# Hybrid attention, SSD and convolution trunk with Strassen projections and final norm

A Trainium2 kernel in Tile, and a series of changes to it. Each change is traced through the code, then its result is given.

The kernel normalises x, projects it with split high and low F32R products, runs four branches (differential attention, windowed attention, SSD and convolution), gates and merges them, and adds the output projection to x before a final row norm. The gate and value projections ("h", 8 groups and 1) and the output projection ("m", 2 groups) use a Strassen-style scheme in `strassen`: "s1" products fill up to eight PSUM tiles, and "s2" products then add onto `ba`, `bd` and `bb` (in a first group "s0" products make `ba` beforehand, and "s2" adds onto `bd` and `bb`). Weight pieces are loaded by `nc.sync`, split by ScalarE and VectorE, and taken from `seq` in order by `next_piece`, which makes them up to `PLA` = 6 keys ahead. In the output phase `residual` adds PSUM results into row tiles, sums squares into `fs` and `ls`, and parks the first group's rows in the DRAM tile `res_d` until `load_rest` fetches them. Tile supplies every semaphore wait, and pool slots bound how far work runs ahead.

## The inputs

The reference program's inputs, by name, type and shape:

~~~text
x: float32 [1, 512, 2048]
norm_w: float32 [1, 2048]
w_in: float32 [1, 2048, 20496]
diff_lambda: float32 [1, 4, 64]
diff_subln_w: float32 [1, 128]
swa_sinks: float32 [1, 16]
ssd_conv_w: float32 [1, 4, 1536]
ssd_conv_b: float32 [1, 1536]
ssd_dt_bias: float32 [1, 16]
ssd_a_log: float32 [1, 16]
ssd_d: float32 [1, 16]
ssd_norm_w: float32 [1, 1024]
conf_conv_w: float32 [1, 31, 1024]
conf_conv_b: float32 [1, 1024]
conf_ln_w: float32 [1, 1024]
conf_ln_b: float32 [1, 1024]
w_branch: float32 [1, 4, 1024, 2048]
w_out: float32 [1, 2048, 2048]
rel_bias: float32 [32, 24]
final_norm_w: float32 [2048]
~~~

## The kernel

This version passes the check below. Parts that the changes do not touch are left out, as marked.

~~~python
import math
from contextlib import ExitStack
import numpy as np
import concourse.bass as bass
import concourse.tile as tile
from concourse import mybir
from concourse._compat import with_exitstack
from concourse.masks import make_identity, make_upper_triangular
F32 = mybir.dt.float32
F32R = mybir.dt.float32r
AF = mybir.ActivationFunctionType
ALU = mybir.AluOpType
AX = mybir.AxisListType
PSUM = bass.MemoryType.PSUM
DRAM = bass.MemoryType.DRAM
P = 128
S = 512
D = 2048
NT = S // P
KT = D // P
BW = 1024
NB = BW // P
EPS = 1e-6
BIG = -1e30
LAM_INIT = 0.8 - 0.6 * math.exp(-0.3 * 0)
AQ, AK, AV, AG = 0, 1024, 2048, 3072
BQ, BK, BV, BG = 4096, 5120, 5376, 5632
CX, CB, CC = 6656, 7680, 7936
CDT, CZ = 8192, 8208
DV, DGT, DG = 9232, 10256, 11280
MG = 12304
N_IN = MG + 4 * D
KH = KT // 2
NGATE = 4 * D // (2 * S)
NGROUP = NGATE + 1
BRANCHES = (2, 3, 0, 1)
EARLY = (CB, CC, CB + P, CC + P, CX, CX + P)
PLA = 6
TCKW = {"schedule_with_timeline_sim": True}
def rest(st, gi):
    return (1, 2) if gi == 0 else (2, 0, 1) if (st, gi) == ("h", NGROUP - 1) else (0, 1, 2)
def build_sequence():
    seq = []
    def proj(col):
        for half in range(2):
            seq.append(("p", col, half))
# ... lines 47 to 49 left out
    def first_products(st):
        for r in range(2):
            for kp in range(KH // 2):
                seq.append(("s0", st, r, kp))
    def groups(st, n):
        for gi in range(n):
            for k in range(KH):
                seq.append(("s1", st, gi, k))
            for r in rest(st, gi):
                for kp in range(KH // 2):
                    seq.append(("s2", st, gi, r, kp))
# ... lines 61 to 97 left out
def hybrid_trunk(ctx, tc, x, norm_w, w_in, diff_lambda, diff_subln_w, swa_sinks, ssd_conv_w,
# ... lines 99 to 101 left out
    V, A, G, T = nc.vector, nc.scalar, nc.gpsimd, nc.tensor
    pools = {}
    def open_pool(name, bufs=1, side="left", **kw):
        pools[name] = tc.tile_pool(name=name, bufs=bufs, side=side, reuse_waits="tile", **kw)
        return pools[name].__enter__()
    def close_pool(*names):
        for name in names:
            pools.pop(name).__exit__(None, None, None)
    const = ctx.enter_context(tc.tile_pool(name="const", bufs=1, side="left"))
    sp = ctx.enter_context(tc.tile_pool(name="sp", bufs=4, side="left"))
    ps = ctx.enter_context(tc.tile_pool(name="ps", bufs=1, space=PSUM))
    dram = ctx.enter_context(tc.tile_pool(name="dram", bufs=1, space=DRAM))
# ... lines 114 to 117 left out
    def next_phase(name):
        if phase:
            close_pool(phase.pop())
        phase.append(name)
        return open_pool(name)
    def acc_tile():
        return ps.tile([P, S], F32, tag="acc", bufs=3, name="acc")
    def tr_tile():
        return ps.tile([P, S], F32, tag="tr", bufs=2, name="tr")
    def s_tile(m):
        return ps.tile([P, S], F32, tag=f"s{m}", name=f"s{m}")
    def o_tile():
        return ps.tile([P, S], F32, tag="o", name="o")
    def tmp(n=S):
        return tp.tile([P, S], F32, tag="t", name="t")[:, :n]
    def early(n=S):
        return tp.tile([P, 516], F32, tag="ev", name="ev")[:, :n]
    def keep(tag):
        return yp.tile([P, S], F32, tag=tag, name="keep_" + tag)
    def hold(dt=F32):
        return tp.tile([P, S], dt, tag="hd", bufs=6, name="hd")
    def split(src, hi, lo):
        A.copy(hi, src)
        V.tensor_tensor(lo, src, hi.bitcast(F32), op=ALU.subtract)
# ... lines 142 to 144 left out
    ident = const.tile([P, P], F32, name="ident")
    make_identity(nc, ident)
    mhalf = const.tile([P, 8], F32, name="mhalf")
    G.memset(mhalf, -0.5)
    tri = const.tile([P, P], F32, name="tri")
    ones = const.tile([P, P], F32, name="ones")
    rows = tmp(3 * P).rearrange("p (a b) -> p a b", a=3)
    def pow_rstd(dst, src, n, scale):
        u = sp.tile([P, 8], F32, tag="pw", name="pw")
        V.tensor_scalar(u[:, :n], src, scale, EPS, op0=ALU.mult, op1=ALU.add)
        G.tensor_tensor(dst, u[:, :n], mhalf[:, :n], op=ALU.pow)
    def row_of_tokens(cols4):
        pt = tr_tile()
        for t in range(NT):
            T.matmul(pt[:, t * P:(t + 1) * P], lhsT=cols4[:, t:t + 1].to_broadcast([P, P]), rhs=ident,
                     start=True, stop=True)
        return pt
# ... lines 162 to 171 left out
    def columns(st, gi):
        if st == "m":
            return gi * S, gi * S + 2 * S
        if gi == NGATE:
            return AV, AV + S
        c = MG + gi // 2 * D + gi % 2 * S
        return c, c + 2 * S
    def halves_of(sh, *srcs, tag="w"):
        hi = (wp if tag == "w" else mgw).tile(sh, F32R, tag=tag + "h", name="wh")
        lo = (wp if tag == "w" else mgw).tile(sh, F32R, tag=tag + "l", name="wl")
        if len(srcs) == 1:
            A.copy(hi, srcs[0])
            V.tensor_tensor(lo, srcs[0], hi.bitcast(F32), op=ALU.subtract)
        else:
            for j, src in enumerate(srcs):
                A.copy(hi[:, j], src)
            for j, src in enumerate(srcs):
                V.tensor_tensor(lo[:, j], src, hi[:, j].bitcast(F32), op=ALU.subtract)
        return hi, lo
    def strassen_piece(key):
# ... lines 192 to 195 left out
        if key[0] == "s1":
            k = key[3]
            if k % 2 == 0:
                y = mgw.tile(sh, F32, tag="vr", name="vr")
                nc.sync.dma_start(y, wv[:, KH + k:KH + k + 2, n2:n2 + S])
                t2s[st, gi, k // 2] = (mgt.tile(sh, F32, tag="t2", name="t2"), y)
            t2, y = t2s[st, gi, k // 2]
            x = wp.tile(sh, F32, tag="wr", name="wr")
# ... lines 204 to 217 left out
        if key[0] == "s0":
            x = wp.tile(sh, F32, tag="wr", name="wr")
            nc.sync.dma_start(x, wv[:, r * KH + 2 * kp:r * KH + 2 * kp + 2, n1:n1 + S])
            return halves_of(sh, x)
        if r == 1 and gi == 0:
            x = wp.tile(sh, F32, tag="wr", name="wr")
# ... lines 224 to 229 left out
        x = wp.tile(sh, F32, tag="wr", name="wr")
# ... lines 231 to 235 left out
    def make_piece(i):
# ... lines 237 to 248 left out
        raw = wp.tile(sh, F32, tag="wr", name="wr")
        nc.sync.dma_start(raw, src)
        hi = wp.tile(sh, F32R, tag="wh", name="wh")
        lo = wp.tile(sh, F32R, tag="wl", name="wl")
        A.copy(hi, raw)
        V.tensor_tensor(lo, raw, hi.bitcast(F32), op=ALU.subtract)
        pieces[i] = (hi, lo)
    def next_piece(key):
        i = state["used"]
        assert seq[i] == key, (seq[i], key)
        state["used"] += 1
        while state["made"] < min(len(seq), i + PLA + 1, state["limit"]):
            make_piece(state["made"])
            state["made"] += 1
        return pieces.pop(i)
    banks = [acc_tile, acc_tile, acc_tile, lambda: s_tile(0), lambda: s_tile(1), tr_tile, tr_tile, o_tile]
    nwc = const.tile([P, KT], F32, name="nwc")
# ... lines 266 to 268 left out
    hhq = [hp.tile([P, 4, S], F32R, tag="hh", name="hh") for _ in range(4)]
    hlq = [hp.tile([P, 4, S], F32R, tag="hl", name="hl") for _ in range(4)]
    hh = [hhq[k // 4][:, k % 4, :] for k in range(KT)]
    hl = [hlq[k // 4][:, k % 4, :] for k in range(KT)]
    ssq = const.tile([P, NT, 4], F32, name="ssq")
    rst = const.tile([P, NT], F32, name="rst")
    rb = const.tile([P, S], F32, name="rb")
    xv = x[0].rearrange("(t p) c -> p t c", p=P)
    xt = []
    def load_x(q):
        xq = []
        for a in range(2):
            xa = ph.tile([P, 2, S], F32, tag="x", bufs=8, name="xt")
            nc.sync.dma_start(xa, xv[:, 2 * a:2 * a + 2, q * S:(q + 1) * S])
            xq += [xa[:, 0], xa[:, 1]]
        xt.append(xq)
# ... lines 285 to 316 left out
    sst = const.tile([P, NT], F32, name="sst")
# ... lines 318 to 322 left out
    def bcast_row(ap, n, name):
        t = const.tile([P, n], F32, name=name)
        nc.sync.dma_start(t, bass.AP(ap.tensor, ap.offset, [[0, P], [1, n]]))
        return t
    VR = [("cb", ssd_conv_b, 12), ("fb", conf_conv_b, 8), ("lw", conf_ln_w, 8),
# ... lines 328 to 333 left out
    NV = base
# ... lines 335 to 337 left out
    cols = const.tile([P, NV + 248], F32, name="cols")
# ... lines 339 to 345 left out
    def col(nm, i):
        return cols[:, off[nm] + i:off[nm] + i + 1]
    def gemm(acc, keys, xs):
        n = 0
        last = len(keys) * 8 - 1
        for key in keys:
            wh, wl = next_piece(key)
            for k in range(8):
                xh, xl = xs[n]
                T.matmul(acc, lhsT=wh[:, k, :], rhs=xh, start=(n == 0), stop=False)
                T.matmul(acc, lhsT=wh[:, k, :], rhs=xl, start=False, stop=False)
                T.matmul(acc, lhsT=wl[:, k, :], rhs=xh, start=False, stop=(n == last))
                n += 1
    hx = list(zip(hh, hl))
    def proj(c, bank=None):
        acc = bank() if bank else acc_tile()
        gemm(acc, [("p", c, 0), ("p", c, 1)], hx)
        return acc
    gate_d = dram.tile([4, NT, P, D], F32, name="gate_d")
    val_d = dram.tile([NT, P, BW], F32, name="val_d")
    y_d = dram.tile([4, NB, P, S], F32, name="y_d")
    raw_d = dram.tile([len(EARLY), P, S], F32, name="raw_d")
    silu_d = dram.tile([3, NB, P, S], F32, name="silu_d")
    a21_d = dram.tile([2, KH // 2, P, 2, S // 2], F32R, name="a21_d")
    H2 = S // 2
    close_pool(phase.pop(), "tp")
    sab = open_pool("sab")
    mgw = open_pool("mgw", 2, "right")
    mgt = open_pool("mgt", 4, "right")
    mge = open_pool("mge", 3, "right")
    state["limit"] = first_up
    sums, aq = {}, {"h": (hhq, hlq)}
    for n in (1, 2, 3):
        sh, sl = (sab.tile([P, KH, H2], F32R, name=f"s{n}{o}") for o in "hl")
        for kp in range(KH // 2):
            sums["h", n, kp] = sh[:, 2 * kp:2 * kp + 2], sl[:, 2 * kp:2 * kp + 2]
    def put(hi, lo, src):
        A.copy(hi, src)
        V.tensor_tensor(lo, src, hi.bitcast(F32), op=ALU.subtract)
    def whole(dst, hi, lo):
        V.tensor_tensor(dst, hi.bitcast(F32), lo.bitcast(F32), op=ALU.add)
    def make_sums(kp):
        x1, x2 = ev_pair(), ev_pair()
        q, rows2 = kp // 2, slice(kp % 2 * 2, kp % 2 * 2 + 2)
        whole(x1, hhq[q][:, rows2], hlq[q][:, rows2])
        a11, a21, a22, s2 = x1[:, :, :H2], x1[:, :, H2:], x2[:, :, :H2], x2[:, :, H2:]
        whole(a22, hhq[q + 2][:, rows2, H2:], hlq[q + 2][:, rows2, H2:])
        V.tensor_tensor(a22, a21, a22, op=ALU.add)
        V.tensor_tensor(s2, a22, a11, op=ALU.subtract)
        V.tensor_tensor(a21, a11, a21, op=ALU.subtract)
        for n, src in ((2, s2), (3, a21), (1, a22)):
            put(*sums["h", n, kp], src)
    def make_s4(kp):
        x = ev_pair()
        q, rows2 = kp // 2, slice(kp % 2 * 2, kp % 2 * 2 + 2)
        for part, o in ((hhq, 0), (hlq, 1)):
            G.dma_start(a21_d[o, kp], part[q][:, rows2, H2:])
        whole(x[:, :, :H2], hhq[q + 2][:, rows2, :H2], hlq[q + 2][:, rows2, :H2])
        whole(x[:, :, H2:], *sums["h", 2, kp])
        V.tensor_tensor(x[:, :, :H2], x[:, :, :H2], x[:, :, H2:], op=ALU.subtract)
        put(hhq[q][:, rows2, H2:], hlq[q][:, rows2, H2:], x[:, :, :H2])
    def stat(st, n, k, t):
        if n == 4 and st == "h" or n == 3 and st == "m":
            return block(st, k, t, 1)
        c = slice(t * P, (t + 1) * P)
        if st == "m" and n < 3:
            c = slice((n - 1) * H2 + t * P, (n - 1) * H2 + (t + 1) * P)
            return [part[:, c] for part in sums["m", k]]
        return [part[:, k % 2, c] for part in sums[st, n, k // 2]]
    def block(st, k, t, half):
        c = slice(half * H2 + t * P, half * H2 + (t + 1) * P)
        return [part[k // 4][:, k % 4, c] for part in aq[st]]
    def mm3(acc, x, w, first, last):
        T.matmul(acc, lhsT=x[0], rhs=w[0], start=first, stop=False)
        T.matmul(acc, lhsT=x[0], rhs=w[1], start=False, stop=False)
        T.matmul(acc, lhsT=x[1], rhs=w[0], start=False, stop=last)
    def ev_pair():
        return mge.tile([P, 2, S], F32, tag="e", name="e")
    def gate_place(gi, half, right, a, last):
        d = a if a is not None and last else ev_pair()
        return [d[:, 0], d[:, 1]]
    def gate(gi, half, t, right, dst, a, bank, spare):
        tt = half * 2 + t
        src = bank
        if a is not None:
            V.tensor_tensor(dst, a, bank, op=ALU.add)
            src = dst
        if gi == NGATE:
            A.activation(dst, src, AF.Copy, scale=rst[:, tt:tt + 1])
            G.dma_start(val_d[tt][:, right * S:(right + 1) * S], dst)
            return
        n = gi % 2 * S + right * 2 * S
        A.activation(dst, src, AF.Sigmoid, scale=rst[:, tt:tt + 1])
        G.dma_start(gate_d[gi // 2, tt][:, n:n + S], dst)
    def early_proj(i, bank, dst):
        acc = proj(EARLY[i], bank) if bank else first[i]
        V.tensor_tensor(dst, acc, rb, op=ALU.mult)
        G.dma_start(raw_d[i], dst)
    def first_products(st, between):
        u2 = ev_pair()
        ba = [acc_tile(), acc_tile()]
        for r in range(2):
            for kp in range(KH // 2):
                wh, wl = next_piece(("s0", st, r, kp))
                for j in range(2):
                    k = 2 * kp + j
                    for t in range(2):
                        x = block(st, r * KH + k, t, 0)
                        for a, b in ((x[0], wh), (x[0], wl), (x[1], wh)):
                            T.matmul(ba[t], lhsT=a, rhs=b[:, j], start=(r == 0 and k == 0 and a is x[0] and b is wh),
                                     stop=(k == KH - 1 and a is x[1]), skip_group_check=True)
            if r == 0:
                for t in range(2):
                    A.copy(u2[:, t], ba[t])
        between(ba)
        return ba, u2
    def first_of_h(ba):
        make_sums(0)
        u = ev_pair()
        for t in range(2):
            gate(0, 0, t, 0, u[:, t], None, ba[t], None)
        for i in range(2, len(EARLY), 2):
            e = ev_pair()
            early_proj(i, o_tile, e[:, 0])
            early_proj(i + 1, tr_tile, e[:, 1])
            make_sums(i // 2)
        make_sums(3)
    def restore():
        for kp in range(KH // 2):
            for part, o in zip((hhq, hlq), range(2)):
                G.dma_start(part[kp // 2][:, kp % 2 * 2:kp % 2 * 2 + 2, H2:], a21_d[o, kp])
    def strassen(st, gi, place, finish, between, after_sums=None):
        if gi == 0:
            ba, u2 = first_products(st, between)
        else:
            ba = [acc_tile(), acc_tile()]
        bc = [s_tile(0), s_tile(1)]
        bd = [tr_tile(), tr_tile()]
        bb = [acc_tile(), o_tile()]
        limit = state["limit"]
        if gi == 0:
            state["limit"] = seq.index(("s2", st, 0, 1, 0)) + 2
        for k in range(KH):
            (xh, xl), (yh, yl) = next_piece(("s1", st, gi, k))
            ends = (k == 0, k == KH - 1)
            for bank, x, w in ((ba, lambda t: block(st, k, t, 0), (xh[0], xl[0])),
                               (bc, lambda t: stat(st, 2, k, t), (yh[:, 0], yl[:, 0])),
                               (bd, lambda t: stat(st, 3, k, t), (yh[:, 1], yl[:, 1])),
                               (bb, lambda t: stat(st, 1, k, t), (xh[1], xl[1]))):
                if w[0] is not None:
                    for t in range(2):
                        mm3(bank[t], x(t), w, *ends)
        if after_sums is not None:
            after_sums()
        if gi > 0:
            u2 = ev_pair()
            for t in range(2):
                A.copy(u2[:, t], ba[t])
        u3 = ev_pair()
        for t in range(2):
            V.tensor_tensor(u2[:, t], u2[:, t], bc[t], op=ALU.add)
        for t in range(2):
            V.tensor_tensor(u3[:, t], u2[:, t], bd[t], op=ALU.add)
        d = place(gi, 1, 1, u3, True)
        for t in range(2):
            finish(gi, 1, t, 1, d[t], u3[:, t], bb[t], bc[t])
        state["limit"] = limit
        for r in rest(st, gi):
            bank, a = (ba, bd, bb)[r], (u2 if r else None)
            d = place(gi, r % 2, r // 2, a, r == rest(st, gi)[-1])
            split_rows = (st, gi, r) == ("m", 1, 2)
            for kps in ([0], [1], [2, 3]) if split_rows else ([kp] for kp in range(KH // 2)):
                w = [next_piece(("s2", st, gi, r, kp)) for kp in kps]
                steps = [(i, j, t) for i in range(len(kps)) for j in range(2) for t in range(2)]
                for i, j, t in sorted(steps, key=lambda a: a[2]) if len(kps) > 1 else steps:
                    k, (wh, wl) = 2 * kps[i] + j, w[i]
                    x = stat(st, 4, k, t) if r == 2 else block(st, KH + k, t, r)
                    T.matmul(bank[t], lhsT=x[0], rhs=wh[:, j], start=False, stop=False, skip_group_check=True)
                    T.matmul(bank[t], lhsT=x[0], rhs=wl[:, j], start=False, stop=False, skip_group_check=True)
                    T.matmul(bank[t], lhsT=x[1], rhs=wh[:, j], start=False, stop=(k == KH - 1), skip_group_check=True)
            if (st, gi, r) == ("h", 0, 1):
                for kp in range(KH // 2):
                    make_s4(kp)
            if (st, gi) == ("h", NGROUP - 1) and r == 2:
                restore()
            for t in range(2):
                finish(gi, r % 2, t, r // 2, d[t], None if a is None else a[:, t], bank[t], bank[t])
    e = ev_pair()
    for i in range(2):
        early_proj(i, None, e[:, i])
    for gi in range(NGROUP):
        strassen("h", gi, gate_place, gate, first_of_h)
    close_pool("mge", "mgt", "mgw", "sab")
    yp = open_pool("yp", NB, "right")
    tp = open_pool("tp", 4, "right")
    ml = open_pool("ml", 2, "right")
    def silu_of(acc, dst):
        sg = early()
        V.tensor_tensor(dst, acc, rb, op=ALU.mult)
        A.activation(sg, dst, AF.Sigmoid)
        V.tensor_tensor(dst, dst, sg, op=ALU.mult)
    alog = bcast_row(ssd_a_log, 16, "alog")
    dtb = bcast_row(ssd_dt_bias, 16, "dtb")
    drow = bcast_row(ssd_d, 16, "drow")
    neg_a = const.tile([P, 16], F32, name="neg_a")
    dcol = const.tile([P, 8], F32, name="dcol")
    dt = const.tile([P, 4, 16], F32, name="dt")
    acum = const.tile([P, 64], F32, name="acum")
    cdec = const.tile([P, 4, 16], F32, name="cdec")
    sdec = const.tile([P, 4, 16], F32, name="sdec")
    acum_d = dram.tile([64, P], F32, name="acum_d")
    def load_dt():
        raw = early(KT * 16).rearrange("p (k c) -> p k c", k=KT)
        nc.sync.dma_start(raw, w_in_v[:, :, CDT:CDT + 16])
        w = ph.tile([P, KT, P], F32R, tag="se", bufs=2, name="dtw")
        A.copy(w[:, :, 0:16], raw)
        V.tensor_tensor(w[:, :, 16:32], raw, w[:, :, 0:16].bitcast(F32), op=ALU.subtract)
        A.copy(w[:, :, 32:P].rearrange("p k (c n) -> p k c n", n=16), raw.unsqueeze(2).to_broadcast([P, KT, 6, 16]))
        return w
    def do_dt(w):
        acc = acc_tile()
        for k in range(KT):
            T.matmul(acc, lhsT=w[:, k, :], rhs=hh[k], start=(k == 0), stop=False)
            T.matmul(acc, lhsT=w[:, k, :], rhs=hl[k], start=False, stop=(k == KT - 1))
        draw = tmp()
        V.tensor_tensor(draw[:32], acc[:32], rb[:32], op=ALU.mult)
# ... lines 572 to 575 left out
        lo = ph.tile([P, 64], F32, tag="d64", bufs=8, name="d64").rearrange("p (t c) -> p t c", t=NT)
        V.tensor_copy(lo, ptv[:, :, 16:32])
        v = ph.tile([P, 64], F32, tag="d64", bufs=8, name="d64").rearrange("p (t c) -> p t c", t=NT)
        V.tensor_tensor(v, ptv[:, :, 0:16], lo, op=ALU.add)
        V.tensor_tensor(v, v, dtb.unsqueeze(1).to_broadcast([P, NT, 16]), op=ALU.add)
        nabs = ph.tile([P, 64], F32, tag="d64", bufs=8, name="d64").rearrange("p (t c) -> p t c", t=NT)
        V.tensor_scalar(nabs, v, -1.0, None, op0=ALU.mult)
        V.tensor_tensor(nabs, nabs, v, op=ALU.min)
        u = ph.tile([P, 64], F32, tag="d64", bufs=8, name="d64").rearrange("p (t c) -> p t c", t=NT)
        A.activation(u, nabs, AF.Exp)
        den = ph.tile([P, 64], F32, tag="d64", bufs=8, name="d64").rearrange("p (t c) -> p t c", t=NT)
# ... lines 587 to 589 left out
        V.tensor_tensor(s1, u, den, op=ALU.mult)
        s2 = den
        V.tensor_tensor(s2, s1, s1, op=ALU.mult)
        pl = nabs
        V.tensor_scalar(pl, s2, 2.0 / 17, 2.0 / 15, op0=ALU.mult, op1=ALU.add)
        for n in (13, 11, 9, 7, 5, 3, 1):
            V.tensor_tensor(pl, pl, s2, op=ALU.mult)
            V.tensor_scalar(pl, pl, 2.0 / n, None, op0=ALU.add)
        V.tensor_tensor(pl, pl, s1, op=ALU.mult)
# ... lines 599 to 602 left out
        da = ph.tile([P, 64], F32, tag="d64", bufs=8, name="d64").rearrange("p (t c) -> p t c", t=NT)
        V.tensor_tensor(da, dt, neg_a.unsqueeze(1).to_broadcast([P, NT, 16]), op=ALU.mult)
        daf = da.rearrange("p t c -> p (t c)")
        pt = tr_tile()
        T.matmul(pt[:, 0:64], lhsT=tri, rhs=daf, start=True, stop=True)
        T.matmul(pt[:, 64:128], lhsT=ones, rhs=daf, start=True, stop=True)
        V.tensor_copy(acum, pt[:, 0:64])
        A.activation(cdec.rearrange("p t c -> p (t c)"), pt[:, 64:128], AF.Exp)
# ... lines 611 to 619 left out
        for hf in range(2):
            V.tensor_copy(dcol[hf * 64:(hf + 1) * 64, :], dv[hf * 64:(hf + 1) * 64, :, hf])
    def conv4(c0, ch, dst):
        pad = early(S + 3)
        G.memset(pad[:, 0:3], 0.0)
        if c0 in EARLY:
            G.dma_start(pad[:, 3:], raw_d[EARLY.index(c0)])
        else:
            V.tensor_tensor(pad[:, 3:], proj(c0), rb, op=ALU.mult)
# ... lines 629 to 633 left out
        A.activation(sg, c, AF.Sigmoid)
        V.tensor_tensor(dst, c, sg, op=ALU.mult)
    ph = next_phase("ssd")
    dtw = load_dt()
    for g in range(2):
        sz = []
        def gate_z():
            z = keep("yl")
            silu_of(proj(CZ + (g * 4 + len(sz)) * P), z)
            sz.append(z)
        bT, cT = hold(), hold()
        xT = []
# ... lines 646 to 660 left out
        xdt = ph.tile([P, NT, S], F32, tag="xdt", name="xdt")
        xdec = ph.tile([P, NT - 1, S], F32, tag="xdec", name="xdec")
# ... lines 663 to 679 left out
        pa = ml.tile([P, 2, S], F32, tag="ml", name="prev_a")
        pb = ml.tile([P, S], F32, tag="ml", name="prev_b")
# ... lines 682 to 695 left out
        for t in range(NT):
            se = ph.tile([P, 2, 8, P], F32, tag="se", bufs=2, name="se")
# ... lines 698 to 740 left out
        rs = sp.tile([P, 8], F32, tag="rs", name="rs")
# ... lines 742 to 747 left out
    def stored_silu(i, c, w):
        sg = hold()
        silu_of(proj(w + c * P), sg)
        G.dma_start(silu_d[i, c], sg)
# ... lines 752 to 760 left out
    csum = ph.tile([P, S], F32, tag="csum", name="csum")
    taps = []
    def run_taps(n):
        for _ in range(min(n, len(taps))):
            taps.pop(0)()
    def conv_taps(c, pad, y):
        def tap(j):
            w = cols[:, NV + j * 8 + c:NV + j * 8 + c + 1]
            if j == 0:
                V.tensor_scalar(y, pad[:, 0:S], w, col("fb", c), op0=ALU.mult, op1=ALU.add)
            else:
                V.scalar_tensor_tensor(y, pad[:, j:j + S], w, y, op0=ALU.mult, op1=ALU.add)
            if j == 30 and c == 0:
                G.tensor_copy(csum, y)
            elif j == 30:
                G.tensor_tensor(csum, csum, y, op=ALU.add)
        return [lambda j=j: tap(j) for j in range(31)]
    for c in range(NB):
# ... lines 779 to 781 left out
        pad = ph.tile([P, 544], F32, tag="pad", bufs=3, name="pad")[:, :S + 30]
# ... lines 783 to 812 left out
    rs = sp.tile([P, 8], F32, tag="rs", name="rs")
    pow_rstd(rs[:, :4], pt[:, :4], 4, 1.0 / BW)
    rd = row_of_tokens(rs)
    rbs = ph.tile([P, S], F32, tag="rbs", name="rbs")
# ... lines 817 to 819 left out
    for c in range(NB):
        sg = hold()
        G.dma_start(sg, silu_d[0, c])
        u = ph.tile([P, S], F32, tag="u", bufs=4, name="u")
        V.tensor_tensor(u, cv[c], rbs, op=ALU.mult)
        s2 = ph.tile([P, S], F32, tag="s2", bufs=4, name="s2")
# ... lines 826 to 831 left out
    rel = const.tile([P, 24], F32, name="rel")
    nc.sync.dma_start(rel[:32], rel_bias)
    nc.sync.dma_start(rel[32:34], ext)
    vec_d = dram.tile([24, 640], F32, name="vec_d")
# ... lines 836 to 844 left out
    def reversed_blocks(ap):
        (ps_, pn), (st, _) = ap.ap
        return bass.AP(ap.tensor, ap.offset + st * (P - 1), [[ps_, pn], [st * P, NT], [-st, P]])
    def blocks(ap):
        return ap.rearrange("p (t r) -> p t r", t=NT)
    def halves(m):
        return slice(m * 64, (m + 1) * 64), slice((1 - m) * 64, (2 - m) * 64)
    def queries(acc, at):
        qs = []
        for m in range(2):
# ... lines 855 to 859 left out
            t = ph.tile([P, S], F32R, tag="qs", bufs=4, name="qs")
# ... lines 861 to 864 left out
    def keys(k, kk, kl):
        for m in range(2):
            own, other = halves(m)
            A.copy(kk[m][own], k[own])
            G.tensor_scalar(kk[m][other], k[own], 1.0, None, op0=ALU.mult)
            V.tensor_tensor(kl[m][own], k[own], kk[m][own].bitcast(F32), op=ALU.subtract)
            A.copy(kl[m][other], kl[m][own].bitcast(F32))
    def scores(dst, qs, i, kk, kl, k0, n):
        q = qs[:, i * P:(i + 1) * P]
        T.matmul(dst[:, :n], lhsT=q, rhs=kk[:, k0:k0 + n], start=True, stop=False)
        T.matmul(dst[:, :n], lhsT=q, rhs=kl[:, k0:k0 + n], start=False, stop=True)
    def toeplitz(dst, head, start, n):
        G.dma_start(dst, bass.AP(vec_d.tensor, vec_d.offset + head * 640 + start, [[1, P], [1, n]]))
    dl = tmp(256)
# ... lines 879 to 882 left out
    l2 = const.tile([P, 2], F32, name="l2")
    V.tensor_reduce(l2, lp, axis=AX.X, op=ALU.add)
    A.activation(l2, l2, AF.Exp)
    nlam = const.tile([P, 1], F32, name="nlam")
    V.tensor_tensor(nlam, l2[:, 1:2], l2[:, 0:1], op=ALU.subtract)
    V.tensor_scalar(nlam, nlam, -LAM_INIT, None, op0=ALU.add)
    slw = const.tile([P, 1], F32, name="slw")
    V.tensor_scalar(slw, col("sl", 0), 1.0 - LAM_INIT, None, op0=ALU.mult)
    for h in range(8):
        tb = ph.tile([P, S], F32, tag="tb", bufs=2, name="tb")
# ... lines 893 to 902 left out
        ss = sp.tile([P, 8], F32, tag="ss", name="ss")
        for i in range(NT):
            n = (i + 1) * P
            mx = sp.tile([P, 2], F32, tag="mx", name="mx")
            sm = sp.tile([P, 2], F32, tag="sm", name="sm")
            pr = ph.tile([P, 2, S], F32, tag="pp", bufs=3, name="pr")[:, :, :n]
# ... lines 909 to 923 left out
            aT = ph.tile([P, S], F32, tag="aT", bufs=3, name="aT")
# ... lines 925 to 932 left out
        rs = sp.tile([P, 8], F32, tag="rs", name="rs")
# ... lines 934 to 944 left out
    for j in range(2):
        kk, kl = [yp.tile([P, S], F32R, tag="yh", name="kk") for _ in range(2)], [hold(F32R), hold(F32R)]
# ... lines 947 to 959 left out
    for j in range(8):
        tb = ph.tile([P, S], F32, tag="tb", bufs=2, name="tb")
# ... lines 962 to 973 left out
        for n in range(NT):
# ... lines 975 to 977 left out
            mx = sp.tile([P, 2], F32, tag="mx", name="mx")
            sm = sp.tile([P, 2], F32, tag="sm", name="sm")
            es = sp.tile([P, 2], F32, tag="es", name="es")
            p = ph.tile([P, S], F32, tag="pb", bufs=4, name="pb")
# ... lines 982 to 990 left out
            for m in range(2):
                pp = p[:, m * 256:m * 256 + nk]
                A.activation(pp, pp, AF.Exp, bias=mx[:, m:m + 1], accum_out=sm[:, m:m + 1])
            A.activation(es, es, AF.Exp)
            V.tensor_tensor(sm, sm, es, op=ALU.add)
# ... lines 996 to 1004 left out
            pT = ph.tile([P, S], F32, tag="aT", bufs=4, name="pT")
            A.copy(pT[:, :2 * nk], pt[:, :2 * nk])
            for m in range(2):
                for b in range(nb):
# ... lines 1009 to 1021 left out
    yq[1], yq[3] = open_pool("y1", 2), open_pool("y3", 2)
    gp = open_pool("gp", 2, "right")
    up = open_pool("up", 2, "right")
    sets = [[acc_tile, acc_tile, acc_tile, lambda: s_tile(0)], [lambda: s_tile(1), tr_tile, tr_tile, o_tile]]
    def load_y(bi):
        his = [yq[bi % 2].tile([P, 4, S], F32R, tag="y", name="yh") for _ in range(2)]
        los = [yq[2 + bi % 2].tile([P, 4, S], F32R, tag="y", name="yl") for _ in range(2)]
        for kp in range(NB // 2):
            raw = wp.tile([P, 2, S], F32, tag="wr", name="wr")
            nc.sync.dma_start(raw, y_d[BRANCHES[bi], 2 * kp:2 * kp + 2].rearrange("k p s -> p k s"))
            r = kp % 2 * 2
            split(raw, his[kp // 2][:, r:r + 2], los[kp // 2][:, r:r + 2])
        return his, los
# ... lines 1035 to 1037 left out
    def turn(nb, hi, lo, srcs):
        pt = sets[nb % 2][turned[0] % 4]()
        turned[0] += 1
        for i, src in enumerate(srcs):
            T.transpose(pt[:, i * P:(i + 1) * P], src, ident)
        put(hi, lo, pt)
    turned = [0]
    def merged_blocks(nb):
        mqh[nb] = (mx if nb > 1 else yq[0]).tile([P, 4, S], F32R, tag="mh" if nb > 1 else "y", name="mh")
        mql[nb] = (mx if nb > 1 else yq[2]).tile([P, 4, S], F32R, tag="ml" if nb > 1 else "y", name="ml")
        def part(m, c):
            return m[:, c * P:(c + 1) * P]
        own = [merged[t, nb] for t in range(NT)]
        if nb < 2:
            s3 = []
            for t in range(2):
                u = up.tile([P, S], F32, tag="u", name="u")
                V.tensor_tensor(u, own[t], own[2 + t], op=ALU.subtract)
                s3.append(u)
        for c in range(4):
            turn(nb, mqh[nb][:, c], mql[nb][:, c], [part(m, c) for m in (own[:2] + s3 if nb < 2 else own)])
        if nb < 2:
            return
# ... lines 1061 to 1064 left out
        for c in range(4):
            pair = [mp.tile([P, S], F32R, tag="m", name="sm") for _ in range(2)]
            sums["m", (nb - 2) * 4 + c] = pair
            turn(nb, *pair, [part(left[i], c) for i in (2, 3, 0, 1)])
        for t in range(2):
            V.tensor_tensor(own[t], own[t], left[t], op=ALU.subtract)
        for c in (0, 2):
            pair = [mp.tile([P, 2, S // 2], F32R, tag="m", name="sm") for _ in range(2)]
            sums["m", 4, (nb - 2) * 2 + c // 2] = pair
            turn(nb, *(o.rearrange("p j t -> p (j t)") for o in pair), [part(own[t], c + j) for j in range(2) for t in range(2)])
    ys = load_y(0)
    state["limit"] = first_m
    for bi, br in enumerate(BRANCHES):
        for nb in range(4):
            gt = gp.tile([P, NT, S], F32, tag="g", name="gt")
            G.dma_start(gt, gate_d[br, :, :, nb * S:(nb + 1) * S].rearrange("t p n -> p t n"))
            if nb == 1 and bi < 3:
                ys_next = load_y(bi + 1)
            accs = [bank() for bank in sets[nb % 2]]
            for k2 in range(NB // 2):
                wh, wl = next_piece(("u", br, nb, k2))
                for j in range(2):
                    k = 2 * k2 + j
                    for t in range(NT):
                        c = slice(t * P, (t + 1) * P)
                        mm3(accs[t], (ys[0][k // 4][:, k % 4, c], ys[1][k // 4][:, k % 4, c]),
                            (wh[:, j], wl[:, j]), k == 0, k == NB - 1)
            for t in range(NT):
                if bi == 0:
                    merged[t, nb] = mp.tile([P, S], F32, tag="m", name="m")
                    V.tensor_tensor(merged[t, nb], accs[t], gt[:, t], op=ALU.mult)
                else:
                    u = up.tile([P, S], F32, tag="u", name="u")
# ... lines 1098 to 1103 left out
    close_pool("up", "gp", "y3", "y1")
    mge = open_pool("mge", 3, "right")
    mgt = open_pool("mgt", 4, "right")
    mgw = open_pool("mgw", 2, "right")
    state["limit"] = len(seq)
    fs = const.tile([P, NT, 4], F32, name="fs")
    res_d = dram.tile([2, 2, P, 2, S], F32, name="res_d")
    xb = x[0].rearrange("(h t p) (e n) -> h e p t n", h=2, t=2, n=S)
    ob = out[0].rearrange("(t p) (e n) -> t e p n", p=P, n=S)
    ls = const.tile([P, NT], F32, name="ls")
    fw, res, parts = [], {}, {}
    def row_tiles():
        return [mp.tile([P, S], F32, tag="m", name="r") for _ in range(2)]
    def res_place(gi, half, right, a, last):
        if gi == 0:
            e = ev_pair()
            G.dma_start(e, xb[half, 2 * right])
            r = [e[:, 0], e[:, 1]]
        else:
            r = res[half, 1 + 2 * right] = row_tiles()
            for t in range(2):
                G.dma_start(r[t], xb[half, 1 + 2 * right][:, t])
        if a is not None:
            for t in range(2):
                V.tensor_tensor(r[t], r[t], a[:, t], op=ALU.add)
        return r
    def other_sums(half):
        last = 1 if half else 3
        for t in range(2):
            part = sp.tile([P, 1], F32, tag="fq", name="fq")
            rows_fs = fs[:, half * 2 + t, :]
            V.memset(rows_fs[:, last:last + 1], D * EPS)
            V.tensor_reduce(part, rows_fs, axis=AX.X, op=ALU.add)
            parts[half, t] = part
    def finish_row(half, t):
        last = 1 if half else 3
        fr = sp.tile([P, 1], F32, tag="fr", name="fr")
        V.tensor_scalar(fr, ls[:, half * 2 + t:half * 2 + t + 1], parts[half, t], 1.0 / D, op0=ALU.add, op1=ALU.mult)
        G.tensor_tensor(fr, fr, mhalf[:, :1], op=ALU.pow)
        for eb in (last, 0, 2, 4 - last):
            r = res[half, eb][t]
            if eb == last or half == 1:
                V.scalar_tensor_tensor(r, r, fr, fw[eb], op0=ALU.mult, op1=ALU.mult)
            elif eb == 2:
                V.tensor_scalar(r, r, fr, None, op0=ALU.mult)
            else:
                A.activation(r, r, AF.Copy, scale=fr)
            (nc.sync if eb % 2 else nc.scalar).dma_start(ob[half * 2 + t, eb], r)
    def residual(gi, half, t, right, dst, a, bank, spare):
        eb = gi + 2 * right
        tt = half * 2 + t
        final = gi == 1 and (half, right) in ((1, 0), (0, 1))
        if final and t == 0:
            other_sums(half)
        V.tensor_tensor(dst, dst, bank, op=ALU.add)
        A.activation(spare, dst, AF.Square, accum_out=ls[:, tt:tt + 1] if final else fs[:, tt, eb:eb + 1])
        if gi == 0:
            G.dma_start(res_d[half, right][:, t], dst)
        if final:
            finish_row(half, t)
        if (gi, half, right, t) == (1, 1, 0, 1):
            for e in (0, 2, 1):
                for r in res[0, e]:
                    V.tensor_tensor(r, r, fw[e], op=ALU.mult)
    def load_rest():
        close_pool("mgw")
        fin = open_pool("fin", 4, "right")
        for eb in range(4):
            f = fin.tile([P, S], F32, tag="f", name="fw")
            G.dma_start(f, bass.AP(final_norm_w.tensor, final_norm_w.offset + eb * S, [[0, P], [1, S]]))
            fw.append(f)
        for half in (1, 0):
            for right in range(2):
                r = res[half, 2 * right] = row_tiles()
                for t in range(2):
                    G.dma_start(r[t], res_d[half, right][:, t])
    def first_of_m(ba):
        d = res_place(0, 0, 0, None, False)
        for t in range(2):
            residual(0, 0, t, 0, d[t], None, ba[t], ba[t])
    strassen("m", 0, res_place, residual, first_of_m)
    strassen("m", 1, res_place, residual, None, load_rest)
    close_pool("fin", "mgt", "mge", "mp", "mx", "y2", "y0", "wp")
_INS = ["x", "norm_w", "w_in", "diff_lambda", "diff_subln_w", "swa_sinks", "ssd_conv_w", "ssd_conv_b",
        "ssd_dt_bias", "ssd_a_log", "ssd_d", "ssd_norm_w", "conf_conv_w", "conf_conv_b", "conf_ln_w",
        "conf_ln_b", "w_branch", "w_out", "rel_bias", "final_norm_w"]
_OUTS = [((1, 512, 2048), "float32")]
# ... lines 1191 to 1209 left out
def kernel(**inputs):
    import concourse.bacc as _bacc
    from concourse.bass_utils import run_bass_kernel_spmd as _run
    nc = _bacc.Bacc("TRN2", target_bir_lowering=False, num_devices=1)
    arrays, args = {}, []
    given = {n: np.ascontiguousarray(inputs[n]) for n in _INS}
    given.update(shape_constants())
    for name, a in given.items():
        arrays[f"in_{name}_dram"] = a
        args.append(nc.dram_tensor(f"in_{name}_dram", a.shape, mybir.dt.from_np(a.dtype), kind="ExternalInput").ap())
    for i, (shape, dtype) in enumerate(_OUTS):
        dt = mybir.dt.from_np(np.dtype(dtype))
        args.append(nc.dram_tensor(f"out_{i}_dram", shape, dt, kind="ExternalOutput").ap())
# ... lines 1223 to 1227 left out
~~~

## The check

Each version is built for the chip and then run in the instruction-level simulator with its race detector on. The run must end, and the outputs must be finite and agree with the reference within bounds. A version can fail by a data race (a PSUM bank conflict among them), a semaphore race, a deadlock, NaN or inf, wrong values, a read of memory that it has not written, or a refusal by the build. The simulator fills memory that was never written with NaN and refuses most reads of bytes that still belong to an earlier tile. Tile gives a tile its slot at its first write; tiles of one tag take their slots in the order in which the code first writes them, while other ready work may be reordered; a deadlock over slots is found when the kernel is built.

## Change 1, to the kernel above

~~~diff
--- before.py
+++ after.py
@@ -513,16 +513,16 @@
         for r in rest(st, gi):
             bank, a = (ba, bd, bb)[r], (u2 if r else None)
             d = place(gi, r % 2, r // 2, a, r == rest(st, gi)[-1])
-            split_rows = (st, gi, r) == ("m", 1, 2)
-            for kps in ([0], [1], [2, 3]) if split_rows else ([kp] for kp in range(KH // 2)):
-                w = [next_piece(("s2", st, gi, r, kp)) for kp in kps]
-                steps = [(i, j, t) for i in range(len(kps)) for j in range(2) for t in range(2)]
-                for i, j, t in sorted(steps, key=lambda a: a[2]) if len(kps) > 1 else steps:
-                    k, (wh, wl) = 2 * kps[i] + j, w[i]
-                    x = stat(st, 4, k, t) if r == 2 else block(st, KH + k, t, r)
-                    T.matmul(bank[t], lhsT=x[0], rhs=wh[:, j], start=False, stop=False, skip_group_check=True)
-                    T.matmul(bank[t], lhsT=x[0], rhs=wl[:, j], start=False, stop=False, skip_group_check=True)
-                    T.matmul(bank[t], lhsT=x[1], rhs=wh[:, j], start=False, stop=(k == KH - 1), skip_group_check=True)
+            for kp in range(KH // 2):
+                wh, wl = next_piece(("s2", st, gi, r, kp))
+                for j in range(2):
+                    k = 2 * kp + j
+                    for t in range(2):
+                        x = stat(st, 4, k, t) if r == 2 else block(st, KH + k, t, r)
+                        T.matmul(bank[t], lhsT=x[0], rhs=wh[:, j], start=False, stop=False, skip_group_check=True)
+                        T.matmul(bank[t], lhsT=x[0], rhs=wl[:, j], start=False, stop=False, skip_group_check=True)
+                        T.matmul(bank[t], lhsT=x[1], rhs=wh[:, j], start=False, stop=(k == KH - 1),
+                                 skip_group_check=True)
             if (st, gi, r) == ("h", 0, 1):
                 for kp in range(KH // 2):
                     make_s4(kp)
~~~

The change drops the special order of the last products of the second "m" group, so every "s2" step takes one piece and alternates the two row tiles. Two things are to be checked: whether the next_piece calls still follow seq key by key, and whether bank[0] and bank[1] each receive every product, with the stop flag on the last one, before finish reads them.

`groups` appends, for each `r` in `rest(st, gi)`, the keys `("s2", st, gi, r, kp)` with `kp` = 0, 1, 2, 3. For ("m", 1) `rest` gives (0, 1, 2), so the group's last four keys have `r` = 2. The new loop passes those four keys to `next_piece` one per step, and `state["used"]` rises by one each time. `assert seq[i] == key` holds on every call.

With `KH` = 8 each step runs `j` and `t` over 0 and 1 with three matmuls each, so each `bank[t]` receives 4 × 2 × 3 = 24. For `r` = 2 the banks are `acc_tile()` and `o_tile()`, separate PSUM tiles, so alternating them mixes no sums. Both were started at `k == 0` of the "s1" loop. The Trainium skill's page "PSUM — Partial Sum Buffer" says a matmul without the first flag adds where the written bit is set.

`k` = 2 · 3 + 1 = 7 puts `stop` on the third matmul of each `t`. `finish` stands after the `kp` loop, and its read of `bank[t]` depends on all those writes.

Verdict: it passes the check.

Result: the version passed the check.

## Change 2, to the kernel above

~~~diff
--- before.py
+++ after.py
@@ -1111,18 +1111,16 @@
     xb = x[0].rearrange("(h t p) (e n) -> h e p t n", h=2, t=2, n=S)
     ob = out[0].rearrange("(t p) (e n) -> t e p n", p=P, n=S)
     ls = const.tile([P, NT], F32, name="ls")
-    fw, res, parts = [], {}, {}
+    fw, res, parts, fins = [], {}, {}, []
     def row_tiles():
         return [mp.tile([P, S], F32, tag="m", name="r") for _ in range(2)]
     def res_place(gi, half, right, a, last):
         if gi == 0:
-            e = ev_pair()
-            G.dma_start(e, xb[half, 2 * right])
-            r = [e[:, 0], e[:, 1]]
-        else:
-            r = res[half, 1 + 2 * right] = row_tiles()
-            for t in range(2):
-                G.dma_start(r[t], xb[half, 1 + 2 * right][:, t])
+            e = a if a is not None and last else ev_pair()
+            return [e[:, 0], e[:, 1]]
+        r = res[half, 1 + 2 * right] = row_tiles()
+        for t in range(2):
+            G.dma_start(r[t], xb[half, 1 + 2 * right][:, t])
         if a is not None:
             for t in range(2):
                 V.tensor_tensor(r[t], r[t], a[:, t], op=ALU.add)
@@ -1152,37 +1150,50 @@
     def residual(gi, half, t, right, dst, a, bank, spare):
         eb = gi + 2 * right
         tt = half * 2 + t
+        if gi == 0:
+            if a is None:
+                A.copy(dst, bank)
+            else:
+                V.tensor_tensor(dst, a, bank, op=ALU.add)
+            G.dma_start(res_d[half, right][:, t], dst)
+            return
         final = gi == 1 and (half, right) in ((1, 0), (0, 1))
         if final and t == 0:
             other_sums(half)
         V.tensor_tensor(dst, dst, bank, op=ALU.add)
         A.activation(spare, dst, AF.Square, accum_out=ls[:, tt:tt + 1] if final else fs[:, tt, eb:eb + 1])
-        if gi == 0:
-            G.dma_start(res_d[half, right][:, t], dst)
+        if (half, right, t) == (0, 0, 1):
+            load_rest()
         if final:
             finish_row(half, t)
         if (gi, half, right, t) == (1, 1, 0, 1):
             for e in (0, 2, 1):
                 for r in res[0, e]:
                     V.tensor_tensor(r, r, fw[e], op=ALU.mult)
-    def load_rest():
+    def load_weights():
         close_pool("mgw")
         fin = open_pool("fin", 4, "right")
+        fins.append(fin)
         for eb in range(4):
             f = fin.tile([P, S], F32, tag="f", name="fw")
             G.dma_start(f, bass.AP(final_norm_w.tensor, final_norm_w.offset + eb * S, [[0, P], [1, S]]))
             fw.append(f)
+    def load_rest():
         for half in (1, 0):
             for right in range(2):
                 r = res[half, 2 * right] = row_tiles()
                 for t in range(2):
-                    G.dma_start(r[t], res_d[half, right][:, t])
+                    tt = half * 2 + t
+                    G.dma_start(r[t], xb[half, 2 * right][:, t])
+                    G.dma_start(r[t], res_d[half, right][:, t], accum_op=ALU.add)
+                    junk = fins[0].tile([P, S], F32, tag="j", bufs=2, name="junk")
+                    A.activation(junk, r[t], AF.Square, accum_out=fs[:, tt, 2 * right:2 * right + 1])
     def first_of_m(ba):
         d = res_place(0, 0, 0, None, False)
         for t in range(2):
             residual(0, 0, t, 0, d[t], None, ba[t], ba[t])
     strassen("m", 0, res_place, residual, first_of_m)
-    strassen("m", 1, res_place, residual, None, load_rest)
+    strassen("m", 1, res_place, residual, None, load_weights)
     close_pool("fin", "mgt", "mge", "mp", "mx", "y2", "y0", "wp")
 _INS = ["x", "norm_w", "w_in", "diff_lambda", "diff_subln_w", "swa_sinks", "ssd_conv_w", "ssd_conv_b",
         "ssd_dt_bias", "ssd_a_log", "ssd_d", "ssd_norm_w", "conf_conv_w", "conf_conv_b", "conf_ln_w",
~~~

The change defers adding x for the first "m" group to load_rest, which loads xb, accumulates res_d onto it by DMA and takes the squares there. Two things are to be checked: whether each accumulating DMA into r[t] runs after the xb load into r[t] and the res_d store have landed, and whether every fs column that other_sums reduces is written before it.

In group 0 `residual` stores `dst` to `res_d[half, right][:, t]` and returns: (0, 0) from `first_of_m`, then (1, 1), (1, 0) and (0, 1). `load_rest` is reached only in group 1, at `(half, right, t) == (0, 0, 1)`. There both DMAs name `r[t]`, and the second reads `res_d`, a pool tile. The overlap on `r[t]` and the read of `res_d` are tracked dependencies and become waits on completion. The Trainium skill's page "DMA: Bandwidth & Descriptors" asks for exactly that wait before an accumulating DMA, and for issue from GpSimd, which `G` is.

Group 1 writes `fs` column `eb` = 1 + 2 · right where `final` is false: column 3 for `tt` 2 and 3, column 1 for `tt` 0 and 1. `load_rest` writes columns 0 and 2 for all four `tt` through `A.activation(junk, ...)`.

`other_sums(1)` follows at (1, 0), sets column 1 by `V.memset` and reduces 0 to 3. `other_sums(0)` follows at (0, 1) and sets column 3. Each reduce finds four written columns.

Verdict: it passes the check.

Result: the version passed the check.

## Change 3, on top of change 2

~~~diff
--- before.py
+++ after.py
@@ -513,16 +513,16 @@
         for r in rest(st, gi):
             bank, a = (ba, bd, bb)[r], (u2 if r else None)
             d = place(gi, r % 2, r // 2, a, r == rest(st, gi)[-1])
-            split_rows = (st, gi, r) == ("m", 1, 2)
-            for kps in ([0], [1], [2, 3]) if split_rows else ([kp] for kp in range(KH // 2)):
-                w = [next_piece(("s2", st, gi, r, kp)) for kp in kps]
-                steps = [(i, j, t) for i in range(len(kps)) for j in range(2) for t in range(2)]
-                for i, j, t in sorted(steps, key=lambda a: a[2]) if len(kps) > 1 else steps:
-                    k, (wh, wl) = 2 * kps[i] + j, w[i]
-                    x = stat(st, 4, k, t) if r == 2 else block(st, KH + k, t, r)
-                    T.matmul(bank[t], lhsT=x[0], rhs=wh[:, j], start=False, stop=False, skip_group_check=True)
-                    T.matmul(bank[t], lhsT=x[0], rhs=wl[:, j], start=False, stop=False, skip_group_check=True)
-                    T.matmul(bank[t], lhsT=x[1], rhs=wh[:, j], start=False, stop=(k == KH - 1), skip_group_check=True)
+            for kp in range(KH // 2):
+                wh, wl = next_piece(("s2", st, gi, r, kp))
+                for j in range(2):
+                    k = 2 * kp + j
+                    for t in range(2):
+                        x = stat(st, 4, k, t) if r == 2 else block(st, KH + k, t, r)
+                        T.matmul(bank[t], lhsT=x[0], rhs=wh[:, j], start=False, stop=False, skip_group_check=True)
+                        T.matmul(bank[t], lhsT=x[0], rhs=wl[:, j], start=False, stop=False, skip_group_check=True)
+                        T.matmul(bank[t], lhsT=x[1], rhs=wh[:, j], start=False, stop=(k == KH - 1),
+                                 skip_group_check=True)
             if (st, gi, r) == ("h", 0, 1):
                 for kp in range(KH // 2):
                     make_s4(kp)
~~~

The change gives the last products of the second "m" group the same piece-by-piece, alternating row order as all other "s2" steps. Two things are to be checked: whether taking one piece at a time keeps the wh and wl slots and the seq order consistent, and whether each bank[t] has its whole sum before residual reads it and finish_row stores the rows.

`next_piece` makes pieces in `seq` order while `made` is below `i + PLA + 1`, so keys `i` to `i + 6` may exist at once. The version it starts from took pieces 2 and 3 together before multiplying by either. The new loop issues the 12 matmuls of piece `kp` (two `j`, two `t`, three products) before it asks for `kp + 1`. Those 12 release the piece's `wh` and `wl` slots and read no later piece, so a later write waits only on earlier keys. The keys run 0, 1, 2, 3, as `groups` appended them.

Each `bank[t]` gets 24 matmuls on top of its "s1" sum, with `stop` on the third one at `k` = 7. The `finish` loop stands after them. `V.tensor_tensor(dst, dst, bank, op=ALU.add)` depends on every write to `bank[t]`; `dst` already holds x and `u2` from `res_place`.

`A.activation(spare, dst, ...)` overwrites that bank only after the read and fills `ls[:, tt:tt + 1]`. `finish_row(0, t)` reads `ls` next, so rows are stored from whole sums.

Verdict: it passes the check.

Result: the version passed the check.

## Change 4, on top of change 1

~~~diff
--- before.py
+++ after.py
@@ -482,9 +482,6 @@
         bc = [s_tile(0), s_tile(1)]
         bd = [tr_tile(), tr_tile()]
         bb = [acc_tile(), o_tile()]
-        limit = state["limit"]
-        if gi == 0:
-            state["limit"] = seq.index(("s2", st, 0, 1, 0)) + 2
         for k in range(KH):
             (xh, xl), (yh, yl) = next_piece(("s1", st, gi, k))
             ends = (k == 0, k == KH - 1)
@@ -509,7 +506,6 @@
         d = place(gi, 1, 1, u3, True)
         for t in range(2):
             finish(gi, 1, t, 1, d[t], u3[:, t], bb[t], bc[t])
-        state["limit"] = limit
         for r in rest(st, gi):
             bank, a = (ba, bd, bb)[r], (u2 if r else None)
             d = place(gi, r % 2, r // 2, a, r == rest(st, gi)[-1])
@@ -1127,44 +1123,33 @@
             for t in range(2):
                 V.tensor_tensor(r[t], r[t], a[:, t], op=ALU.add)
         return r
-    def other_sums(half):
-        last = 1 if half else 3
+    def finish_rows(half):
         for t in range(2):
-            part = sp.tile([P, 1], F32, tag="fq", name="fq")
-            rows_fs = fs[:, half * 2 + t, :]
-            V.memset(rows_fs[:, last:last + 1], D * EPS)
-            V.tensor_reduce(part, rows_fs, axis=AX.X, op=ALU.add)
-            parts[half, t] = part
-    def finish_row(half, t):
-        last = 1 if half else 3
-        fr = sp.tile([P, 1], F32, tag="fr", name="fr")
-        V.tensor_scalar(fr, ls[:, half * 2 + t:half * 2 + t + 1], parts[half, t], 1.0 / D, op0=ALU.add, op1=ALU.mult)
-        G.tensor_tensor(fr, fr, mhalf[:, :1], op=ALU.pow)
-        for eb in (last, 0, 2, 4 - last):
-            r = res[half, eb][t]
-            if eb == last or half == 1:
-                V.scalar_tensor_tensor(r, r, fr, fw[eb], op0=ALU.mult, op1=ALU.mult)
-            elif eb == 2:
-                V.tensor_scalar(r, r, fr, None, op0=ALU.mult)
-            else:
-                A.activation(r, r, AF.Copy, scale=fr)
-            (nc.sync if eb % 2 else nc.scalar).dma_start(ob[half * 2 + t, eb], r)
+            tt = half * 2 + t
+            fq = sp.tile([P, 1], F32, tag="fq", name="fq")
+            fr = sp.tile([P, 1], F32, tag="fr", name="fr")
+            V.tensor_reduce(fq, fs[:, tt, :], axis=AX.X, op=ALU.add)
+            pow_rstd(fr, fq, 1, 1.0 / D)
+            for eb in (0, 2, 1, 3):
+                r = res[half, eb][t]
+                if (half, eb) == (0, 3):
+                    V.scalar_tensor_tensor(r, r, fr, fw[eb], op0=ALU.mult, op1=ALU.mult)
+                elif eb % 2:
+                    A.activation(r, r, AF.Copy, scale=fr)
+                else:
+                    V.tensor_scalar(r, r, fr, None, op0=ALU.mult)
+                (nc.sync if eb % 2 else nc.scalar).dma_start(ob[tt, eb], r)
     def residual(gi, half, t, right, dst, a, bank, spare):
         eb = gi + 2 * right
-        tt = half * 2 + t
-        final = gi == 1 and (half, right) in ((1, 0), (0, 1))
-        if final and t == 0:
-            other_sums(half)
         V.tensor_tensor(dst, dst, bank, op=ALU.add)
-        A.activation(spare, dst, AF.Square, accum_out=ls[:, tt:tt + 1] if final else fs[:, tt, eb:eb + 1])
+        A.activation(spare, dst, AF.Square, accum_out=fs[:, half * 2 + t, eb:eb + 1])
         if gi == 0:
             G.dma_start(res_d[half, right][:, t], dst)
-        if final:
-            finish_row(half, t)
-        if (gi, half, right, t) == (1, 1, 0, 1):
-            for e in (0, 2, 1):
-                for r in res[0, e]:
-                    V.tensor_tensor(r, r, fw[e], op=ALU.mult)
+            return
+        if (half, right) != (0, 1):
+            G.tensor_tensor(dst, dst, fw[eb], op=ALU.mult)
+        if t == 1 and (half, right) in ((1, 0), (0, 1)):
+            finish_rows(half)
     def load_rest():
         close_pool("mgw")
         fin = open_pool("fin", 4, "right")
~~~

The change removes the state["limit"] cap inside strassen and replaces other_sums and finish_row by finish_rows, with weight products moved into residual. Two things are to be checked: whether pieces made up to PLA ahead without that cap find wp and mgt slots free without a circular wait, and whether every row in res is multiplied by its fw[eb] exactly once before its store to ob.

`next_piece` is still bounded by `i + PLA + 1`, so at most seven pieces, keys `i` to `i + 6`, exist, made in `seq` order. A key's matmuls read that key's piece alone, so a `wp` slot is freed by work that needs no later piece. `mgt` has 4 slots and a group takes 4 `t2` tiles, one per even `k`; `t2s` is keyed by `gi`, and the next group's first `t2` comes after this group's "s2" keys in `seq`. Every wait points back, and no circle forms.

In group 1 `residual` multiplies `dst` by `fw[eb]` with `eb` = 1 + 2 · right: `res[1, 3]`, `res[0, 1]` and `res[1, 1]`. `finish_rows` covers `res[0, 3]`. Each odd block is weighted once.

Blocks 0 and 2 come from `load_rest`, which ends with `G.dma_start(r[t], res_d[half, right][:, t])`. Group 0 returns before the product, and `finish_rows` gives even blocks only `V.tensor_scalar(r, r, fr, None, op0=ALU.mult)`. Nothing reads `fw[0]` or `fw[2]`, so columns 0–511 and 1024–1535 of every row are stored without `final_norm_w`.

Verdict: it gives wrong values.

Result: the version gave wrong values.

~~~text
output 0 (1, 512, 2048): relative error 6.217e-01 (under 2e-2 is asked for); farthest at (0, 26, 128): 4.6087236404418945 for 41.81963348388672
~~~

## Change 5, on top of change 1

~~~diff
--- before.py
+++ after.py
@@ -482,9 +482,6 @@
         bc = [s_tile(0), s_tile(1)]
         bd = [tr_tile(), tr_tile()]
         bb = [acc_tile(), o_tile()]
-        limit = state["limit"]
-        if gi == 0:
-            state["limit"] = seq.index(("s2", st, 0, 1, 0)) + 2
         for k in range(KH):
             (xh, xl), (yh, yl) = next_piece(("s1", st, gi, k))
             ends = (k == 0, k == KH - 1)
@@ -509,7 +506,6 @@
         d = place(gi, 1, 1, u3, True)
         for t in range(2):
             finish(gi, 1, t, 1, d[t], u3[:, t], bb[t], bc[t])
-        state["limit"] = limit
         for r in rest(st, gi):
             bank, a = (ba, bd, bb)[r], (u2 if r else None)
             d = place(gi, r % 2, r // 2, a, r == rest(st, gi)[-1])
@@ -1110,61 +1106,47 @@
     res_d = dram.tile([2, 2, P, 2, S], F32, name="res_d")
     xb = x[0].rearrange("(h t p) (e n) -> h e p t n", h=2, t=2, n=S)
     ob = out[0].rearrange("(t p) (e n) -> t e p n", p=P, n=S)
-    ls = const.tile([P, NT], F32, name="ls")
-    fw, res, parts = [], {}, {}
+    fw, res = [], {}
     def row_tiles():
         return [mp.tile([P, S], F32, tag="m", name="r") for _ in range(2)]
     def res_place(gi, half, right, a, last):
         if gi == 0:
-            e = ev_pair()
-            G.dma_start(e, xb[half, 2 * right])
-            r = [e[:, 0], e[:, 1]]
-        else:
-            r = res[half, 1 + 2 * right] = row_tiles()
-            for t in range(2):
-                G.dma_start(r[t], xb[half, 1 + 2 * right][:, t])
+            e = a if a is not None and last else ev_pair()
+            return [e[:, 0], e[:, 1]]
+        r = res[half, 1 + 2 * right] = row_tiles()
+        for t in range(2):
+            G.dma_start(r[t], xb[half, 1 + 2 * right][:, t])
         if a is not None:
             for t in range(2):
                 V.tensor_tensor(r[t], r[t], a[:, t], op=ALU.add)
         return r
-    def other_sums(half):
-        last = 1 if half else 3
+    def finish_rows(half):
         for t in range(2):
-            part = sp.tile([P, 1], F32, tag="fq", name="fq")
-            rows_fs = fs[:, half * 2 + t, :]
-            V.memset(rows_fs[:, last:last + 1], D * EPS)
-            V.tensor_reduce(part, rows_fs, axis=AX.X, op=ALU.add)
-            parts[half, t] = part
-    def finish_row(half, t):
-        last = 1 if half else 3
-        fr = sp.tile([P, 1], F32, tag="fr", name="fr")
-        V.tensor_scalar(fr, ls[:, half * 2 + t:half * 2 + t + 1], parts[half, t], 1.0 / D, op0=ALU.add, op1=ALU.mult)
-        G.tensor_tensor(fr, fr, mhalf[:, :1], op=ALU.pow)
-        for eb in (last, 0, 2, 4 - last):
-            r = res[half, eb][t]
-            if eb == last or half == 1:
-                V.scalar_tensor_tensor(r, r, fr, fw[eb], op0=ALU.mult, op1=ALU.mult)
-            elif eb == 2:
-                V.tensor_scalar(r, r, fr, None, op0=ALU.mult)
-            else:
-                A.activation(r, r, AF.Copy, scale=fr)
-            (nc.sync if eb % 2 else nc.scalar).dma_start(ob[half * 2 + t, eb], r)
+            tt = half * 2 + t
+            fq = sp.tile([P, 1], F32, tag="fq", name="fq")
+            fr = sp.tile([P, 1], F32, tag="fr", name="fr")
+            V.tensor_reduce(fq, fs[:, tt, :], axis=AX.X, op=ALU.add)
+            pow_rstd(fr, fq, 1, 1.0 / D)
+            for eb in (0, 2, 1, 3):
+                r = res[half, eb][t]
+                if (half, eb) == (0, 3):
+                    V.scalar_tensor_tensor(r, r, fr, fw[eb], op0=ALU.mult, op1=ALU.mult)
+                elif eb % 2:
+                    A.activation(r, r, AF.Copy, scale=fr)
+                else:
+                    V.tensor_scalar(r, r, fr, None, op0=ALU.mult)
+                (nc.sync if eb % 2 else nc.scalar).dma_start(ob[tt, eb], r)
     def residual(gi, half, t, right, dst, a, bank, spare):
         eb = gi + 2 * right
-        tt = half * 2 + t
-        final = gi == 1 and (half, right) in ((1, 0), (0, 1))
-        if final and t == 0:
-            other_sums(half)
         V.tensor_tensor(dst, dst, bank, op=ALU.add)
-        A.activation(spare, dst, AF.Square, accum_out=ls[:, tt:tt + 1] if final else fs[:, tt, eb:eb + 1])
+        A.activation(spare, dst, AF.Square, accum_out=fs[:, half * 2 + t, eb:eb + 1])
         if gi == 0:
             G.dma_start(res_d[half, right][:, t], dst)
-        if final:
-            finish_row(half, t)
-        if (gi, half, right, t) == (1, 1, 0, 1):
-            for e in (0, 2, 1):
-                for r in res[0, e]:
-                    V.tensor_tensor(r, r, fw[e], op=ALU.mult)
+            return
+        if (half, right) != (0, 1):
+            G.tensor_tensor(dst, dst, fw[eb], op=ALU.mult)
+        if t == 1 and (half, right) in ((1, 0), (0, 1)):
+            finish_rows(half)
     def load_rest():
         close_pool("mgw")
         fin = open_pool("fin", 4, "right")
@@ -1177,6 +1159,7 @@
                 r = res[half, 2 * right] = row_tiles()
                 for t in range(2):
                     G.dma_start(r[t], res_d[half, right][:, t])
+                    G.tensor_tensor(r[t], r[t], fw[2 * right], op=ALU.mult)
     def first_of_m(ba):
         d = res_place(0, 0, 0, None, False)
         for t in range(2):
~~~

The change removes the state["limit"] cap, finishes rows in finish_rows with weights applied earlier, and makes res_place return a or a new ev_pair for the first group. Two things are to be checked: whether dst holds x plus any a when residual adds bank in that group, and whether pieces made without the cap find wp and mgt slots free without a circular wait.

`first_of_m` calls `res_place(0, 0, 0, None, False)`. With `a` None the new line `e = a if a is not None and last else ev_pair()` returns a fresh pair, and no DMA or copy writes it. `residual` then runs `V.tensor_tensor(dst, dst, bank, op=ALU.add)`, whose input is that same `dst`. The pair gets its slot at this instruction, which also reads it.

Those bytes belonged to `gt`. `gp` and `up` were opened on the right side and closed, and `mge` opens on that side next: 3 × 4 KiB laid over the 2 × 8 KiB of `gp`. The read meets an earlier gate tile and is refused; on a chip old gate values would be added into the row. (1, 0) repeats this, since `r` = 1 is not last, and its `u2` is never added.

A second fault is that `xb[half, 2 * right]` is loaded nowhere, so blocks 0 and 2 lack x; that would show only in the stored output, after the refused read. Without the cap, pieces still come in `seq` order within `i + PLA + 1`, and no key's matmuls need a later piece.

Verdict: it reads memory that it has not written, or goes out of bounds.

Result: the version read memory that it had not written, or went out of bounds.

~~~text
RuntimeError: Attempt to read data for sbuf tensor e_17688 (id: 2512) accessed memory that's potentially conflicting with
  - gt_17233 (line 1075, id: 2437)
~~~
